# A change to a kernel

A Trainium2 kernel in Tile for eight cores. Each change is traced through the code before it is run; then its result is given, and at the end why.

## The inputs

From the reference program:

~~~python
D_MODEL = 1024
BATCH = 1
SEQ = 256
DEPTH = 2
GRID_W = 64
CTX_LEN = 256
D_FF = 2816
N_MOD = 9
N_BRANCH = 3
FOURIER_GROUPS = 4
FOURIER_CH = 64
RET_HEADS = 6
RET_QK = 32
RET_V = 64
RET_CHUNK = 128
DIFF_HEADS = 6
DIFF_QK = 32
DIFF_V = 64
Q_BLOCK = 128
ROPE_BASE = 10000.0
EPS = 1e-6
F_W = FOURIER_GROUPS * FOURIER_CH
RET_QW = RET_HEADS * RET_QK
RET_VW = RET_HEADS * RET_V
DIFF_QW = DIFF_HEADS * 2 * DIFF_QK
DIFF_VW = DIFF_HEADS * DIFF_V
D_IN = F_W + 2 * RET_QW + 2 * RET_VW + 2 * DIFF_QW + DIFF_VW + N_BRANCH * D_MODEL
kernel_name = "hybrid_fourier_retention_diffattn_dit"
_drawn_inputs = setup_float32
def setup_float32(seed: int = 0) -> dict:
    key = jax.random.key(0)
    ks = jax.random.split(key, 20)
    f32 = jnp.float32
    def nrm(k, shape, scale):
        return jax.random.normal(k, shape, f32) * scale
    base_logit = jnp.log(2.0 ** (5.0 + jnp.arange(RET_HEADS, dtype=f32)) - 1.0)
    return {
        "x": nrm(ks[0], (BATCH, SEQ, D_MODEL), 1.0),
        "c": nrm(ks[1], (BATCH, D_MODEL), 1.0),
        "ctx": nrm(ks[2], (BATCH, CTX_LEN, D_MODEL), 1.0),
        "c_ctx": nrm(ks[3], (D_MODEL,), 1.0),
        "w_ada": nrm(ks[4], (DEPTH, D_MODEL, N_MOD * D_MODEL), 0.5 * D_MODEL ** -0.5),
        "b_ada": nrm(ks[5], (DEPTH, N_MOD * D_MODEL), 0.02),
        "norm_g": 1.0 + nrm(ks[6], (DEPTH, 3, D_MODEL), 0.02),
        "ffn_w1": nrm(ks[7], (DEPTH, 2, D_MODEL, D_FF), D_MODEL ** -0.5),
        "ffn_w3": nrm(ks[8], (DEPTH, 2, D_MODEL, D_FF), D_MODEL ** -0.5),
        "ffn_w2": nrm(ks[9], (DEPTH, 2, D_FF, D_MODEL), D_FF ** -0.5),
        "w_in": nrm(ks[10], (DEPTH, D_MODEL, D_IN), D_MODEL ** -0.5),
        "ret_decay_logit": base_logit + nrm(ks[11], (DEPTH, 2, RET_HEADS), 0.01),
        "diff_lambda": nrm(ks[12], (DEPTH, 4, DIFF_QK), 0.1),
        "diff_subln": 1.0 + nrm(ks[13], (DEPTH, DIFF_V), 0.02),
        "w_branch_f": nrm(ks[14], (DEPTH, F_W, D_MODEL), F_W ** -0.5),
        "w_branch_r": nrm(ks[15], (DEPTH, RET_VW, D_MODEL), RET_VW ** -0.5),
        "w_branch_d": nrm(ks[16], (DEPTH, DIFF_VW, D_MODEL), DIFF_VW ** -0.5),
        "w_out": nrm(ks[17], (DEPTH, D_MODEL, D_MODEL), D_MODEL ** -0.5),
        "final_g": 1.0 + nrm(ks[18], (D_MODEL,), 0.02),
    }
def setup_float32(seed=0):
    import zlib
    import numpy as np
    out = dict(_drawn_inputs(seed))
    spreads = {}
    factors = {'norm_g': 5.538, 'diff_subln': 26.972, 'final_g': 8.547}
    for name, (base, spread) in spreads.items():
        noise = np.random.default_rng([zlib.crc32(name.encode()), seed]).standard_normal(out[name].shape)
        drawn = base * np.exp(spread * noise) if base else spread * noise
        out[name] = jnp.asarray(drawn.astype(out[name].dtype))
    for name, factor in factors.items():
        out[name] = (out[name] * factor).astype(out[name].dtype)
    return out
def setup_inputs():
    return {k: jnp.asarray(v).astype(jnp.bfloat16) for k, v in setup_float32(0).items()}
~~~

## The kernel

This version passes the check below. Parts that the changes do not touch are left out, as marked.

~~~python
import math
import numpy as np
import ml_dtypes
from concourse import mybir, bass
ALL = ("core_a", "core_b", "hbm")
D = 1024
# ... lines 7 to 14 stand in the diff
        "w_branch_f": (None, None, ALL),
        "w_branch_r": (None, None, ALL),
        "w_branch_d": (None, None, ALL),
        "w_out": (None, ALL, None),
    }
def _tables():
    L = 256
    order = np.array([32 * s + 16 * t + q for t in range(2) for s in range(8) for q in range(16)])
    pos = order.astype(np.float64)
    inv_r = 10000.0 ** (-np.arange(0, 32, 2) / 32.0)
    inv_a = 10000.0 ** (-np.arange(0, 16, 2) / 16.0)
    rows = (order // 64).astype(np.float64)
    cols = (order % 64).astype(np.float64)
# ... lines 28 to 40 left out
    big = np.concatenate([tabA, tabB, tabC, delta.reshape(128, 512)], 1).astype(np.float32)
    ang = 2 * np.pi * np.outer(order, order) / L
    cl = np.cos(ang) / 16.0
    sl = -np.sin(ang) / 16.0
    lt = np.stack([cl.reshape(2, 128, L), sl.reshape(2, 128, L)], 0)
    lt = lt.transpose(2, 0, 1, 3).reshape(128, 4 * L)
    angc = 2 * np.pi * np.outer(np.arange(64), np.arange(64)) / 64
    cc, sc = np.cos(angc) / 8.0, np.sin(angc) / 8.0
    cst = np.concatenate(
        [np.concatenate([cc[:, 32 * h:32 * h + 32], sc[:, 32 * h:32 * h + 32]], 1) for h in range(2)], 1
    )
    ident = np.eye(128)
    sel = np.tile(np.eye(16), (8, 1))
# ... lines 54 to 60 stand in the diff
    f16 = mybir.dt.float16
    f32 = mybir.dt.float32
    AF = mybir.ActivationFunctionType
    ALU = mybir.AluOpType
    AX = mybir.AxisListType
    G = [list(range(8))]
    V, S, T, P = nc.vector, nc.scalar, nc.tensor, nc.gpsimd
# ... lines 68 to 77 stand in the diff
    def wdma(out, in_):
        i = nc.sync.dma_start(out=out, in_=in_)
        ins_ = i.ins if hasattr(i, "ins") else i
        if len(chain) >= DEPTH:
            tc.add_manual_dep(ins_, chain[-DEPTH].name,
                              mybir.DependencyInfo(mybir.DependencyClass.Sync, mybir.DependencyReason.DATA),
                              reason="pace weight loads")
        chain.append(ins_)
        return i
    def nm(b):
        uid[0] += 1
        return f"{b}_{uid[0]}"
    with tc.sbuf_pool(name="const", bufs=1) as cp, tc.sbuf_pool(name="wts", bufs=1) as wp, \
            tc.sbuf_pool(name="act", bufs=2) as ap, tc.psum_pool(name="ps", bufs=8) as pp:
        def ps(dt=f32):
            return pp.tile([128, 512 if dt == f32 else 1024], dt, name=nm("ps"), tag="ps")
        def at(shape, dt, tag, bufs=2):
            return ap.tile(shape, dt, name=nm(tag), tag=tag, bufs=bufs)
# ... lines 96 to 116 stand in the diff
        ident = small[:, 0:128]
        blk = small[:, 128:256]
# ... lines 119 to 128 stand in the diff
            w = wp.tile([128, 8, n], bf, name=f"wada{l}_{p}", tag=f"wada{p}" if p in (0, 4) else "wadam", bufs=1 if p in (0, 4) else 2)
            src = ins["w_ada"][l].rearrange("(k p) f -> p k f", p=128)
            if p < 4:
                src = src[:, :, 2048 * p:2048 * (p + 1)][:, :, bass.ds(pid * 256, 256)]
            else:
# ... lines 134 to 153 stand in the diff
            W["ffn", l, f] = (w1, w3, w2)
        def load_mix(l):
            wm = wp.tile([128, 8, 640], bf, name=f"wm{l}", tag="wm", bufs=1)
            src = ins["w_in"][l].rearrange("(k p) f -> p k f", p=128)
            def seg(dst, base, n, total, idx):
                wdma(wm[:, :, dst:dst + n], src[:, :, base:base + total][:, :, bass.ds(idx * n, n)])
# ... lines 160 to 164 left out
            seg(448, 0, 64, 256, pid // 2)
# ... lines 166 to 171 left out
            for w0, n, rows, nme in ((8, 2, 128, "w_branch_f"), (0, 4, 96, "w_branch_r"), (4, 4, 96, "w_branch_d")):
                bsrc = ins[nme][l].rearrange("(r a c) n -> a r c n", a=n, c=16)
                for a in range(n):
                    wdma(wb[0:rows, w0 + a, :], bsrc[a])
            wo = wp.tile([128, D], bf, name=f"wo{l}", tag="wo", bufs=1)
            wdma(wo[:], ins["w_out"][l])
            W["mix", l] = (wm, wg, wb, wo)
        def prep_mix(l):
            wm = W["mix", l][0]
            for k in range(0, 8, 4):
                ks = slice(k, k + 4)
                for (s0, d0, grp, hw) in ((0, 128, 4, 16), (64, 192, 8, 8), (320, 256, 8, 8)):
                    a = wm[:, ks, s0:s0 + grp * hw].rearrange("p k (g h) -> p k g h", h=hw)
                    b = wm[:, ks, d0:d0 + grp * hw].rearrange("p k (g h) -> p k g h", h=hw)
# ... lines 186 to 193 stand in the diff
        tabA, tabB, tabC = big[:, 0:256], big[:, 256:512], big[:, 512:768]
        delta = big[:, 768:1280]
        cst = ct([128, 64], bf, "cst")
        wdma(cst[:], cst_d[:, bass.ds((pid % 2) * 64, 64)])
        wdma(small[:, 400:1424], small_d[:, 400:1424])
        lg_raw = ct([128, 4, 1], bf, "lg_raw")
        wdma(lg_raw[:], ins["ret_decay_logit"].rearrange("l d h -> (l d) h")[:, bass.ds(hd, 1)].partition_broadcast(128))
        lv = ct([128, 256], bf, "lv")
# ... lines 202 to 207 stand in the diff
        load_ffn(1, 0)
# ... lines 209 to 229 stand in the diff
                mods[l, s] = ct([128, 9, 8], f32, f"mods{l}{s}")
        def ada(l, plist):
            np_ = sum(2 if p < 4 else 1 for p in plist)
            pt = ps()
            i = 0
            for p in plist:
                for a in range(2 if p < 4 else 1):
                    for k in range(8):
                        T.matmul(pt[:, 4 * i:4 * i + 4], lhsT=wada[l, p][:, k, 128 * a:128 * a + 128],
                                 rhs=sc[:, k, :], start=(k == 0), stop=(k == 7))
                    i += 1
            mine = at([128, 2 * np_], f32, f"mmine{np_}", 1)
            pv4 = pt[:, 0:4 * np_].rearrange("p (i h s) -> p i h s", h=2, s=2)
            mv = mine[:].rearrange("p (i s) -> p i s", s=2)
            V.tensor_copy(mv, pv4[:, :, 0, :])
            V.tensor_tensor(out=mv, in0=mv, in1=pv4[:, :, 1, :], op=ALU.add)
            every = at([128, 8, 2 * np_], f32, f"mall{np_}", 1)
            with tc.collective(replica_groups=G, shared_outs=[every[:]], sems=1, stream="m") as cc:
                inc = cc.remote_dma_broadcast_einops(every[:], mine[:], remote_sem=cc.sems[0], repeat="R p f -> S p R f")
                cc.wait_inc(cc.sems[0], inc, acquire=[every[:]])
            ev = every[:].rearrange("p r (i s) -> p r i s", s=2)
            bias = bg if l == 0 else bg2
            i = 0
            for p in plist:
                for s in range(2):
                    if p < 4:
                        V.tensor_tensor(
                            out=mods[l, s][:, 2 * p:2 * p + 2, :].rearrange("p j k -> p (j k)").rearrange("p (r a) -> p r a", a=2),
                            in0=ev[:, :, i:i + 2, s],
                            in1=bias[:, 16 * p:16 * p + 16].rearrange("p (r a) -> p r a", a=2), op=ALU.add)
                    else:
                        V.tensor_tensor(out=mods[l, s][:, 8, :], in0=ev[:, :, i, s], in1=bias[:, 64:72], op=ALU.add)
                i += 2 if p < 4 else 1
        Acoef, Gcoef = {}, {}
        def derive_A(l, n):
            for s in range(2):
                a = ct([128, 8], f32, f"A{l}{n}{s}")
# ... lines 267 to 272 stand in the diff
                a = ct([128, 8], f32, f"G{l}{n}{s}")
# ... lines 274 to 287 stand in the diff
        def norm_stats(s, A):
# ... lines 289 to 308 stand in the diff
            w = 512 if hl else 256
            hb = at([128, 512], f16, f"hb{s}", 1)
            hv = hb[:, 0:256].rearrange("p (k t) -> p k t", k=8)
            if hl:
                V.tensor_tensor(out=xn[:], in0=xn[:], in1=bk(B), op=ALU.add)
                V.tensor_copy(hv, xn[:])
                V.tensor_tensor(out=hb[:, 256:512].rearrange("p (k t) -> p k t", k=8), in0=xn[:], in1=hv, op=ALU.subtract)
            else:
                V.tensor_tensor(out=hv, in0=xn[:], in1=bk(B), op=ALU.add)
            hg = at([128, 8, 512], f16, f"hg{s}", 1)
            hgw = hg[:].rearrange("p r w -> p (r w)")[:, 0:8 * w].rearrange("p (r w) -> p r w", r=8)
            with tc.collective(replica_groups=G, shared_outs=[hg[:]], sems=1, stream=STR[s]) as cc:
                inc = cc.remote_dma_broadcast_einops(hgw, hb[:, 0:w], remote_sem=cc.sems[0], repeat="R p f -> S p R f")
                cc.wait_inc(cc.sems[0], inc, acquire=[hg[:]])
            return hgw.rearrange("p r (k t q) -> p k t r q", t=2, q=16)
        def send_y(s, y, hl=False):
            w = 4096 if hl else 2048
            rv = at([128, 4096], f16, f"hg{s}", 1)
            with tc.collective(replica_groups=G, shared_outs=[rv[:]], sems=1, stream=STR[s]) as cc:
                inc = cc.remote_dma_broadcast_einops(
                    rv[:, 0:w], y[:, 0:w], remote_sem=cc.sems[0], rearrange="R (S q) f -> S (R q) f")
                cc.wait_inc(cc.sems[0], inc, acquire=[rv[:]])
            return rv, w
        def residual(s, rvw, l, n):
            rv, w = rvw
            pt = ps()
# ... lines 335 to 343 left out
        def down(s, gs, wsl, hl=False, mid=None):
            y = at([128, 4096], f16, f"y{s}", 1)
            n = len(gs)
            for t in range(2):
                if t == 1 and mid is not None:
                    mid()
                for h in range(2):
                    pt = ps()
# ... lines 352 to 362 left out
        def ffn_up(s, hg, l, f):
            w1, w3, w2 = W["ffn", l, f]
            hl = l == 0 and f == 0
            nk = 16 if hl else 8
            gs, idx = [], []
            for mi, (m0, mw) in enumerate(MT):
# ... lines 369 to 382 left out
                else:
                    V.scalar_tensor_tensor(out=g[0:mw, 0:256], in0=t[0:mw, :], scalar=1.0 / 32, in1=pa[0:mw, 256:512], op0=ALU.mult, op1=ALU.mult)
                    gs.append(g[0:mw, 0:256])
                    idx.append(mi)
            return gs, (lambda i: w2[0:MT[idx[i]][1], idx[i], :]), hl
        z = ct([128, 4], f32, "z")
        za = ct([128, 4], f32, "za")
        lg = ct([128, 4], f32, "lg")
        nlg = ct([128, 4], f32, "nlg")
        lg256 = ct([128, 4], f32, "lg256")
        lam_init = [0.8 - 0.6 * math.exp(-0.3 * l) for l in range(2)]
        lvp = ct([128, 4, 32], f32, "lvp")
        lsum = ct([128, 4], f32, "lsum")
# ... lines 396 to 401 stand in the diff
            S.activation(za[:], za[:], AF.Exp)
            S.activation(za[:], za[:], AF.Ln, bias=1.0)
            V.tensor_scalar(out=lg[:], in0=z[:], scalar1=0.0, scalar2=None, op0=ALU.min)
            V.tensor_tensor(out=lg[:], in0=lg[:], in1=za[:], op=ALU.subtract)
            V.tensor_scalar(out=nlg[:], in0=lg[:], scalar1=-1.0, scalar2=None, op0=ALU.mult)
            V.tensor_scalar(out=lg256[:], in0=lg[:], scalar1=256.0, scalar2=None, op0=ALU.mult)
            lv4 = lv[:].rearrange("p (a b d) -> p a b d", b=2, d=32)
            V.tensor_tensor(out=lvp[:], in0=lv4[:, :, 0, :], in1=lv4[:, :, 1, :], op=ALU.mult)
            V.reduce_sum(lsum[:], lvp[:], axis=AX.X)
            S.activation(lsum[:], lsum[:], AF.Exp)
            l2 = lsum[:].rearrange("p (l a) -> p l a", a=2)
            V.tensor_tensor(out=nlam[:], in0=l2[:, :, 1], in1=l2[:, :, 0], op=ALU.subtract)
# ... lines 414 to 417 left out
        def decay(l):
            f_, b_ = 2 * l, 2 * l + 1
            d = at([128, 4, 256], f32, "D", 1)
            t1 = at([128, 512], f32, "ropeA", 1)
            dx = d[:, 2:4, :].rearrange("p a b -> p (a b)")
            dc = d[:, 0:2, :].rearrange("p a b -> p (a b)")
            V.tensor_scalar(out=t1[:], in0=delta, scalar1=lg[:, f_:f_ + 1], scalar2=None, op0=ALU.mult)
            V.scalar_tensor_tensor(out=t1[:], in0=delta, scalar=nlg[:, b_:b_ + 1], in1=t1[:], op0=ALU.mult, op1=ALU.min)
            S.activation(t1[:], t1[:], AF.Exp)
            V.scalar_tensor_tensor(out=dx, in0=delta, scalar=0.0, in1=t1[:], op0=ALU.is_equal, op1=ALU.add)
            t2 = at([128, 512], f32, "ropeC", 1)
            S.activation(t2[:], delta, AF.Exp, scale=lg[:, f_:f_ + 1], bias=lg256[:, f_:f_ + 1])
            S.activation(dc, delta, AF.Exp, scale=nlg[:, b_:b_ + 1], bias=lg256[:, b_:b_ + 1])
            V.tensor_tensor(out=dc, in0=dc, in1=t2[:], op=ALU.add)
            Dm[l] = d
        SCL = 32.0 ** -0.5
        def project(l, s, hg, kv):
            wm = W["mix", l][0]
            kr, kd, vt = kv
# ... lines 437 to 439 left out
            def proj(dst, col, m, lo=False):
                nk = 16 if (lo and hl) else 8
# ... lines 442 to 447 left out
            res = {}
# ... lines 449 to 458 left out
            if full:
                qa = at([32, 256], f16, f"qa{s}", 1)
                qd = at([128, 2, 256], f16, f"qd{s}", 1)
                res["qa"], res["qd"] = qa, qd
            if s == 0:
# ... lines 464 to 476 left out
                split(kd[:, :, 256:512], tcc[64:128, :])
            else:
                S.activation(kr[0:32, 0:256], pa[32:64, 0:256], AF.Copy, scale=SCL)
                if full:
                    V.tensor_copy(qa[0:32, :], pa[0:32, 0:256])
                    split(qd, pa[64:128, 0:256])
                pc = ps()
                proj(pc[64:128, 0:256], 320, 64, True)
                split(kd[:, :, 0:256], pc[64:128, 0:256])
            if not full:
                return None
            pd = ps()
            proj(pd[:, 0:256], 384, 128)
# ... lines 490 to 498 stand in the diff
            res["X"], res["uT"] = X, uT
            return res
        def gates(l, s, hg):
            wg = W["mix", l][1]
            gt = at([128, 3, 256], f32, f"gt{s}", 1)
            for b in range(3):
                pg = ps()
                for k in range(8):
# ... lines 507 to 516 stand in the diff
            fab = at([128, 128], f16, f"fab{s}", 1)
            S.copy(fab[:], fa[:, 0:128])
            fy = ps()
            n = 0
            for t in range(2):
                for j in range(2):
                    T.matmul(fy[0:32, 0:256], lhsT=fab[:, 64 * t + 32 * j:64 * t + 32 * j + 32],
                             rhs=small[:, LT + 512 * j + 256 * t:LT + 512 * j + 256 * t + 256], start=(n == 0), stop=(n == 3))
# ... lines 525 to 564 stand in the diff
            for t in range(nt):
# ... lines 566 to 577 stand in the diff
                i1 = cc.remote_dma_broadcast_einops(fg[:], fT[:], remote_sem=cc.sems[0], repeat="R (a c) t -> S (R c) a t", sizes={"a": 2, "c": 16})
                i2 = cc.remote_dma_broadcast_einops(og[:], o[:], remote_sem=cc.sems[0], repeat="R (a c) t -> S (R c) a t", sizes={"a": 8, "c": 16})
                cc.wait_inc(cc.sems[0], i1 + i2, acquire=[og[:], fg[:]])
            return og, fg
        def merge(l, s, gt, og, fg):
            wb, wo = W["mix", l][2], W["mix", l][3]
            acc = None
            for b, (w0, n, src, rows) in enumerate(((8, 2, fg, 128), (0, 4, og, 96), (4, 4, og, 96))):
                pm = ps()
                for i in range(n):
                    si = i if b < 2 else 4 + i
                    T.matmul(pm[:, 0:256], lhsT=wb[0:rows, w0 + i, :], rhs=src[0:rows, si, :], start=(i == 0), stop=(i == n - 1))
                V.scalar_tensor_tensor(out=gt[:, b, :], in0=gt[:, b, :], scalar=1.0, in1=pm[:, 0:256], op0=ALU.add, op1=ALU.mult)
            V.tensor_tensor(out=gt[:, 0, :], in0=gt[:, 0, :], in1=gt[:, 1, :], op=ALU.add)
# ... lines 592 to 605 stand in the diff
            u = ffn_up(0, hg[0], l, f)
            residual(1, rv[1], l, n)
            def nrm():
                hg[1] = norm_gather(1, *after)
            rv[0] = down(0, *u, mid=nrm)
# ... lines 611 to 661 stand in the diff
        for k in range(8):
            T.transpose(pt[0:32, 128 * k:128 * k + 128], fb[:, k, :], ident)
        ob = at([32, 1024], bf, "rT0", 1)
        V.tensor_copy(ob[:], pt[0:32, :])
        oa = at([128, 2048], bf, "y0", 1)
        with tc.collective(replica_groups=G, shared_outs=[oa[:]], sems=1, stream="x") as cc:
            inc = cc.remote_dma_broadcast_einops(oa[:], ob[:], remote_sem=cc.sems[0], repeat="R (t q) f -> S (R q) (t f)", sizes={"t": 2, "q": 16})
# ... lines 669 to 672 left out
~~~

## The check

Each version is built for the chip and then run in the instruction-level simulator with its race detector on. The run must end, and the outputs must be finite and agree with the reference within bounds. A version can fail by a data race, a semaphore race, a deadlock, NaN or inf, wrong values, a read of memory that it has not written, or a refusal by the build. The simulator fills memory that was never written with NaN and refuses most reads of bytes that still belong to an earlier tile. Tile gives a tile its slot at its first write; tiles of one tag take their slots in the order in which the code first writes them, while other ready work may be reordered; a deadlock over slots is found when the kernel is built. The race detector takes semaphore waits and drains, with what follows from them, as order. Queue order serves between TensorE's matmuls and transposes, except in the row-tile case below; on another engine it does not order a compute instruction's write after an earlier compute instruction's read, whatever the distance. It also counts as data races, when nothing orders them, two engines on one PSUM bank and 32-partition quadrant, reads included; two matmuls from different row tiles of one tiling mode into one bank and quadrant; and two Pool instructions in which different Q7 cores both read or both write the same 16 partitions, the cores being counted from each operand's start partition. A wait on an engine's compute instruction covers its earlier compute instructions. Most reads of SBUF or PSUM bytes last written under another tensor's name are refused, padding included.

## Change 1, to the kernel above

~~~diff
--- before.py
+++ after.py
@@ -7,8 +7,6 @@
 FF = 352
 def input_shard_spec():
     return {
-        "x": (None, ALL, None),
-        "ctx": (None, ALL, None),
         "ffn_w1": (None, None, None, ALL),
         "ffn_w3": (None, None, None, ALL),
         "ffn_w2": (None, None, ALL, None),
@@ -54,7 +52,11 @@
     blk = np.kron(np.eye(2), np.ones((64, 64))) / 64.0
     ones = np.ones((128, 128)) / 1024.0
     small = np.concatenate([ident, blk, ones, sel, lt], 1)
-    return big, small.astype(ml_dtypes.bfloat16), np.concatenate([cst, cst], 0).astype(ml_dtypes.bfloat16)
+    hi = np.float32(np.asarray(1e-6).astype(ml_dtypes.bfloat16))
+    eps = np.ones((2, 384))
+    eps[0, 0:128] = hi
+    eps[1, 0:128] = 1e-6 - float(hi)
+    return eps.astype(ml_dtypes.bfloat16), big, small.astype(ml_dtypes.bfloat16), np.concatenate([cst, cst], 0).astype(ml_dtypes.bfloat16)
 def kernel(tc, ins, outs):
     nc = tc.nc
     bf = mybir.dt.bfloat16
@@ -68,10 +70,11 @@
     out = outs[0]
     pid = nc.partition_id()
     hd = nc.snap(pid % 6) if hasattr(nc, "snap") else pid % 6
-    big_np, small_np, cst_np = _tables()
+    eps_np, big_np, small_np, cst_np = _tables()
     big_d = nc.inline_tensor(big_np, name="tab_big")
     small_d = nc.inline_tensor(small_np, name="tab_small")
     cst_d = nc.inline_tensor(cst_np, name="tab_cst")
+    eps_d = nc.inline_tensor(eps_np, name="tab_eps")
     uid = [0]
     chain = []
     DEPTH = 3
@@ -96,21 +99,20 @@
         def ct(shape, dt, name):
             return cp.tile(shape, dt, name=name)
         i32 = mybir.dt.int32
-        def rsqrt(src, n, tag):
-            m = at([128, n], f32, tag + "m", 1)
+        def rsqrt(m, n, tag):
             y = at([128, n], f32, tag + "y", 1)
             a = at([128, n], f32, tag + "a", 1)
-            V.tensor_scalar(out=m[:], in0=src, scalar1=1e-6, scalar2=None, op0=ALU.add)
-            V.tensor_scalar(out=a[:].bitcast(i32), in0=m[:].bitcast(i32), scalar1=1, scalar2=None, op0=ALU.arith_shift_right)
-            V.tensor_scalar(out=y[:].bitcast(i32), in0=a[:].bitcast(i32), scalar1=-1.0, scalar2=float(0x5F375A86), op0=ALU.mult, op1=ALU.add)
-            for _ in range(2):
-                V.tensor_tensor(out=a[:], in0=y[:], in1=y[:], op=ALU.mult)
-                V.scalar_tensor_tensor(out=a[:], in0=a[:], scalar=-0.5, in1=m[:], op0=ALU.mult, op1=ALU.mult)
-                V.scalar_tensor_tensor(out=y[:], in0=a[:], scalar=1.5, in1=y[:], op0=ALU.add, op1=ALU.mult)
+            V.tensor_scalar(out=y[:].bitcast(i32), in0=m.bitcast(i32), scalar1=-0.5, scalar2=float(0x5F375A86), op0=ALU.mult, op1=ALU.add)
+            V.tensor_tensor(out=a[:], in0=y[:], in1=y[:], op=ALU.mult)
+            V.tensor_tensor(out=a[:], in0=a[:], in1=m, op=ALU.mult)
+            V.scalar_tensor_tensor(out=a[:], in0=a[:], scalar=-10.0 / 3.0, in1=a[:], op0=ALU.add, op1=ALU.mult)
+            V.scalar_tensor_tensor(out=y[:], in0=a[:], scalar=5.0, in1=y[:], op0=ALU.add, op1=ALU.mult)
             return y
         rowsA = ct([128, 128], bf, "rowsA")
-        rowsB = ct([88, 128], bf, "rowsB")
+        rowsB = ct([72, 128], bf, "rowsB")
+        rowsC = ct([16, 128], bf, "rowsC")
         small = ct([128, 1424], bf, "small")
+        epst = ct([2, 384], bf, "epst")
         ident16 = ct([128, 128], f16, "ident16")
         xs = ct([32, 1024], bf, "xs_in")
         cs_ = ct([32, 1024], bf, "cs_in")
@@ -119,10 +121,6 @@
         ones = small[:, 256:384]
         sel = small[:, 384:400]
         LT = 400
-        nc.sync.dma_start(out=rowsB[72:80, :], in_=ins["c"].rearrange("o (t p) -> (o t) p", p=128))
-        nc.sync.dma_start(out=rowsB[80:88, :], in_=ins["c_ctx"].rearrange("(t p) -> t p", p=128))
-        nc.sync.dma_start(out=rowsB[0:72, :], in_=ins["b_ada"][1].rearrange("(t p) -> t p", p=128))
-        nc.scalar.dma_start(out=small[:, 0:400], in_=small_d[:, 0:400])
         wada = {}
         def load_ada(l, p):
             n = 256 if p < 4 else 128
@@ -134,20 +132,27 @@
                 src = src[:, :, 8192:9216][:, :, bass.ds(pid * 128, 128)]
             wdma(w[:], src)
             wada[l, p] = w
+        nc.sync.dma_start(out=rowsC[0:8, :], in_=ins["c"].rearrange("o (t p) -> (o t) p", p=128))
+        nc.sync.dma_start(out=rowsC[8:16, :], in_=ins["c_ctx"].rearrange("(t p) -> t p", p=128))
+        load_ada(0, 0)
+        nc.scalar.dma_start(out=small[:, 0:400], in_=small_d[:, 0:400])
+        raw = {}
+        for s, nme in ((1, "ctx"), (0, "x")):
+            raw[s] = at([128, 2, 1024], bf, f"y{s}", 1)
+            src = ins[nme][0].rearrange("(s t q) f -> t s q f", t=2, q=16)
+            for t in range(2):
+                nc.scalar.dma_start(out=raw[s][:, t, :], in_=src[t])
+        nc.sync.dma_start(out=rowsA[0:72, :], in_=ins["b_ada"][0].rearrange("(t p) -> t p", p=128))
+        nc.sync.dma_start(out=rowsA[72:120, :], in_=ins["norm_g"].rearrange("l n (t p) -> (l n t) p", p=128))
+        nc.sync.dma_start(out=rowsA[120:128, :], in_=ins["final_g"].rearrange("(t p) -> t p", p=128))
         V.tensor_copy(ident16[:], ident)
-        load_ada(0, 0)
-        nc.scalar.dma_start(out=xs[:], in_=ins["x"][0])
-        nc.scalar.dma_start(out=cs_[:], in_=ins["ctx"][0])
-        nc.scalar.dma_start(out=rowsA[0:72, :], in_=ins["b_ada"][0].rearrange("(t p) -> t p", p=128))
-        nc.scalar.dma_start(out=rowsA[72:120, :], in_=ins["norm_g"].rearrange("l n (t p) -> (l n t) p", p=128))
-        nc.scalar.dma_start(out=rowsA[120:128, :], in_=ins["final_g"].rearrange("(t p) -> t p", p=128))
         W = {}
         def load_ffn(l, f):
             w1 = wp.tile([128, 8, FF], bf, name=f"w1_{l}{f}", tag="w1", bufs=3)
             w3 = wp.tile([128, 8, FF], bf, name=f"w3_{l}{f}", tag="w3", bufs=3)
             w2 = wp.tile([128, 3, D], bf, name=f"w2_{l}{f}", tag="w2", bufs=3)
-            for w, nme in ((w1, "ffn_w1"), (w3, "ffn_w3")):
-                for k in (0, 4):
+            for k in (0, 4):
+                for w, nme in ((w1, "ffn_w1"), (w3, "ffn_w3")):
                     wdma(w[:, k:k + 4, :], ins[nme][l, f][128 * k:128 * k + 512].rearrange("(k p) f -> p k f", p=128))
             for i, r in ((0, 128), (1, 128), (2, 96)):
                 wdma(w2[0:r, i, :], ins["ffn_w2"][l, f][128 * i:128 * i + r, :])
@@ -186,8 +191,12 @@
                     for o in range(2):
                         S.copy(b[:, :, o::2, :], a[:, :, 1 - o::2, :])
         load_ffn(0, 0)
-        for p in range(1, 5):
-            load_ada(0, p)
+        load_ada(0, 1)
+        load_ada(0, 2)
+        wdma(xs[:], ins["x"][0][bass.ds(pid * 32, 32), :])
+        wdma(cs_[:], ins["ctx"][0][bass.ds(pid * 32, 32), :])
+        wdma(epst[:], eps_d[:])
+        wdma(rowsB[:], ins["b_ada"][1].rearrange("(t p) -> t p", p=128))
         load_mix(0)
         big = ct([128, 1280], f32, "big")
         wdma(big[:], big_d[:])
@@ -202,6 +211,8 @@
         wdma(lv[:], ins["diff_lambda"].rearrange("l a d -> (l a d)").partition_broadcast(128))
         sub_raw = ct([128, 2], bf, "sub_raw")
         wdma(sub_raw[64:128, :], ins["diff_subln"].rearrange("l v -> v l"))
+        load_ada(0, 3)
+        load_ada(0, 4)
         load_ffn(0, 1)
         for p in range(5):
             load_ada(1, p)
@@ -209,21 +220,25 @@
         load_mix(1)
         load_ffn(1, 1)
         bg = ct([128, 128], f32, "bg")
-        bg2 = ct([128, 88], f32, "bg2")
+        bg2 = ct([128, 72], f32, "bg2")
+        cT = ct([128, 16], f32, "cT")
         pt = ps(bf)
-        T.transpose(pt[:, 0:88], rowsB[:], ident[0:88, 0:88])
-        V.tensor_copy(bg2[:], pt[:, 0:88])
-        pt = ps(bf)
-        T.transpose(pt[:, 0:128], rowsA[:], ident)
-        V.tensor_copy(bg[:], pt[:, 0:128])
+        T.transpose(pt[:, 0:16], rowsC[:], ident[0:16, 0:16])
+        V.tensor_copy(cT[:], pt[:, 0:16])
         th = ct([128, 16], f32, "th_c")
-        S.activation(th[:], bg2[:, 72:88], AF.Tanh, scale=0.5)
-        V.scalar_tensor_tensor(out=th[:], in0=th[:], scalar=1.0, in1=bg2[:, 72:88], op0=ALU.add, op1=ALU.mult)
+        S.activation(th[:], cT[:], AF.Tanh, scale=0.5)
+        V.scalar_tensor_tensor(out=th[:], in0=th[:], scalar=1.0, in1=cT[:], op0=ALU.add, op1=ALU.mult)
         V.tensor_scalar(out=th[:], in0=th[:], scalar1=0.5, scalar2=None, op0=ALU.mult)
         sc = ct([128, 8, 4], f16, "sc")
         thv = th[:].rearrange("p (s k) -> p k s", s=2)
         V.tensor_copy(sc[:, :, 0:2], thv)
         V.tensor_tensor(out=sc[:, :, 2:4], in0=thv, in1=sc[:, :, 0:2], op=ALU.subtract)
+        fg_s = ct([128, 8], f32, "fg_s")
+        def small_params():
+            pt = ps(bf)
+            T.transpose(pt[:, 0:128], rowsA[:], ident)
+            V.tensor_copy(bg[:], pt[:, 0:128])
+            V.tensor_scalar(out=fg_s[:], in0=bg[:, 120:128], scalar1=0.375, scalar2=None, op0=ALU.mult)
         mods = {}
         for l in range(2):
             for s in range(2):
@@ -267,6 +282,8 @@
                 off = 72 + (l * 3 + n) * 8
                 V.scalar_tensor_tensor(out=a[:], in0=mods[l, s][:, 3 * n + 1, :], scalar=1.0, in1=bg[:, off:off + 8],
                                        op0=ALU.add, op1=ALU.mult)
+                if l + n > 0:
+                    V.tensor_scalar(out=a[:], in0=a[:], scalar1=0.375, scalar2=None, op0=ALU.mult)
                 Acoef[l, n, s] = (a[:], mods[l, s][:, 3 * n, :])
         def derive_G(l, n):
             for s in range(2):
@@ -274,14 +291,53 @@
                 V.tensor_scalar(out=a[:], in0=mods[l, s][:, 3 * n + 2, :], scalar1=0.5 if n == 1 else 8.0, scalar2=None, op0=ALU.mult)
                 Gcoef[l, n, s] = a[:]
         STR = ["x", "c"]
-        xT = []
-        for s, src in enumerate((xs, cs_)):
-            pt = ps(bf)
-            for k in range(8):
-                T.transpose(pt[:, 32 * k:32 * k + 32], src[:, 128 * k:128 * k + 128], ident[0:32, 0:32])
-            t = ct([128, 8, 32], f32, f"xT{s}")
-            V.tensor_copy(t[:].rearrange("p k t -> p (k t)"), pt[:, 0:256])
-            xT.append(t)
+        xT = [ct([128, 8, 32], f32, f"xT{s}") for s in range(2)]
+        def own_rows():
+            for s, src in enumerate((xs, cs_)):
+                pt = ps(bf)
+                for k in range(8):
+                    T.transpose(pt[:, 32 * k:32 * k + 32], src[:, 128 * k:128 * k + 128], ident[0:32, 0:32])
+                V.tensor_copy(xT[s][:].rearrange("p k t -> p (k t)"), pt[:, 0:256])
+        def first_stats(s):
+            ss = at([128, 2], f32, f"ss{s}", 1)
+            for t in range(2):
+                junk = at([128, 1024], bf, "rT0" if t == 0 else "aT0", 1)
+                if t == 0:
+                    S.activation(junk[:], raw[s][:, t, :], AF.Square, accum_out=ss[:, t:t + 1])
+                else:
+                    V.scalar_tensor_tensor(out=junk[:], in0=raw[s][:, t, :], scalar=1.0, in1=raw[s][:, t, :], op0=ALU.mult, op1=ALU.mult,
+                                           accum_out=ss[:, t:t + 1])
+            V.tensor_scalar(out=ss[:], in0=ss[:], scalar1=1.0 / 1024, scalar2=1e-6, op0=ALU.mult, op1=ALU.add)
+            r = rsqrt(ss[:], 2, f"r0{s}")
+            V.tensor_scalar(out=r[:], in0=r[:], scalar1=0.375, scalar2=None, op0=ALU.mult)
+            dgs = []
+            for t in range(2):
+                dg = at([128, 2, 128], f16, f"dg{s}", 2)
+                V.tensor_scalar(out=dg[:, 0, :], in0=ident, scalar1=r[:, t:t + 1], scalar2=None, op0=ALU.mult)
+                V.scalar_tensor_tensor(out=dg[:, 1, :], in0=ident, scalar=r[:, t:t + 1], in1=dg[:, 0, :], op0=ALU.mult, op1=ALU.subtract)
+                dgs.append(dg)
+            return dgs
+        def first_h(s, dg):
+            A, B = Acoef[0, 0, s]
+            hg = at([128, 8, 512], f16, f"hg{s}", 1)
+            hv = hg[:].rearrange("p r (j t) -> p (r j) t", j=2)
+            for kk in range(4):
+                pt = ps()
+                for k in (2 * kk, 2 * kk + 1):
+                    for t in range(2):
+                        for j in range(2):
+                            o = 256 * (k % 2) + 128 * t
+                            T.matmul(pt[:, o:o + 128], lhsT=raw[s][:, t, 128 * k:128 * k + 128], rhs=dg[t][:, j, :], start=(j == 0), stop=(j == 1))
+                for k in (2 * kk, 2 * kk + 1):
+                    src = pt[:, 256 * (k % 2):256 * (k % 2) + 256]
+                    t32 = at([128, 256], f32, f"ft{s}", 2)
+                    S.activation(t32[:], src, AF.Identity, scale=A[:, k:k + 1], bias=B[:, k:k + 1])
+                    if k % 2 == 0:
+                        V.tensor_copy(hv[:, k, :], t32[:])
+                    else:
+                        S.copy(hv[:, k, :], t32[:])
+                    V.tensor_tensor(out=hv[:, 8 + k, :], in0=t32[:], in1=hv[:, k, :], op=ALU.subtract)
+            return hv
         def bk(ap_):
             return ap_.unsqueeze(2).to_broadcast([128, 8, 32])
         stat = {}
@@ -289,20 +345,16 @@
             sq = at([128, 8, 32], bf, f"sq{s}", 1)
             S.activation(sq[:], xT[s][:], AF.Square)
             xa = at([128, 8, 32], f32, f"xn{s}", 1)
-            if A is not None:
-                V.tensor_tensor(out=xa[:], in0=xT[s][:], in1=bk(A), op=ALU.mult)
+            V.tensor_tensor(out=xa[:], in0=xT[s][:], in1=bk(A), op=ALU.mult)
             pt = ps()
+            T.matmul(pt[:, 0:32], lhsT=epst[:, 0:128], rhs=epst[:, 128:160], start=True, stop=False)
             for k in range(8):
-                T.matmul(pt[:, 0:32], lhsT=ones, rhs=sq[:, k, :], start=(k == 0), stop=(k == 7))
+                T.matmul(pt[:, 0:32], lhsT=ones, rhs=sq[:, k, :], start=False, stop=(k == 7))
             r = rsqrt(pt[:, 0:32], 32, f"rq{s}")
             return xa, r
-        def norm_gather(s, l, n, pre=None):
+        def norm_gather(s, l, n):
             A, B = Acoef[l, n, s]
-            if pre is None:
-                xa, r = norm_stats(s, A)
-            else:
-                xa, r = pre
-                V.tensor_tensor(out=xa[:], in0=xT[s][:], in1=bk(A), op=ALU.mult)
+            xa, r = norm_stats(s, A)
             xn = at([128, 8, 32], f32, f"gy{s}", 1)
             V.tensor_tensor(out=xn[:], in0=xa[:], in1=r[:].unsqueeze(1).to_broadcast([128, 8, 32]), op=ALU.mult)
             hl = l == 0 and n < 2
@@ -396,6 +448,9 @@
         nlam = ct([128, 2], f32, "nlam")
         subl = ct([128, 2], f32, "subl")
         def aux():
+            pt = ps(bf)
+            T.transpose(pt[:, 0:72], rowsB[:], ident[0:72, 0:72])
+            V.tensor_copy(bg2[:], pt[:, 0:72])
             V.tensor_copy(z[:], lg_raw[:].rearrange("p a o -> p (a o)"))
             V.tensor_scalar(out=za[:], in0=z[:], scalar1=-1.0, scalar2=None, op0=ALU.mult)
             V.tensor_tensor(out=za[:], in0=za[:], in1=z[:], op=ALU.min)
@@ -490,9 +545,9 @@
             X = at([128, 256], f32, f"X{s}", 1)
             gh = at([64, 256], f32, f"gh{s}", 1)
             S.activation(X[0:64, :], pd[0:64, 0:256], AF.Tanh, scale=0.5)
-            S.activation(gh[:], pd[0:64, 0:256], AF.Copy, scale=0.5)
+            S.activation(gh[:], pd[0:64, 0:256], AF.Copy, scale=0.1875)
             V.scalar_tensor_tensor(out=X[0:64, :], in0=X[0:64, :], scalar=1.0, in1=gh[:], op0=ALU.add, op1=ALU.mult)
-            V.memset(X[64:128, :], 1.0)
+            V.memset(X[64:128, :], 0.375)
             V.tensor_scalar(out=X[64:128, :], in0=X[64:128, :], scalar1=subl[64:128, l:l + 1], scalar2=None, op0=ALU.mult)
             uT = at([128, 256], f16, f"uT{s}", 1)
             V.tensor_copy(uT[64:128, :], pd[64:128, 0:256])
@@ -507,10 +562,8 @@
                     T.matmul(pg[:, 0:256], lhsT=wg[:, k, b, :], rhs=hg[:, k], start=(k == 0), stop=(k == 7))
                 S.activation(gt[:, b, :], pg[:, 0:256], AF.Tanh, scale=0.5)
             return gt
-        def heads(l, s, res, kv):
-            kr, kd, vt = kv
-            qa, qd, X, uT = res["qa"], res["qd"], res["X"], res["uT"]
-            nt = 4 if s == 0 else 2
+        def fourier(s, res):
+            uT = res["uT"]
             fa = ps()
             for t in range(2):
                 T.matmul(fa[:, 64 * t:64 * t + 64], lhsT=uT[64:128, 128 * t:128 * t + 128], rhs=cst[64:128, :], start=True, stop=True)
@@ -525,40 +578,66 @@
                     n += 1
             fT = at([32, 256], f16, f"fT{s}", 1)
             S.copy(fT[:], fy[0:32, 0:256])
-            aT = at([128, nt, 256], f16, f"aT{s}", 1)
+            res["fT"] = fT
+        def scores(l, s, res, kv):
+            kr, kd, vt = kv
+            qa, qd = res["qa"], res["qd"]
+            nt = 4 if s == 0 else 2
             nk = 128 * nt
+            mx = at([128, 4], f32, f"mx{s}", 1)
+            sm = at([128, 4], f32, f"sm{s}", 1)
+            prs = []
+            pairs = ((0, 0), (1, 0), (0, 1)) if l == 0 else ((0, 0),)
             for qt in range(2):
-                pr = at([128, 2, nk], f16, f"pr{s}", 1)
-                mx = at([128, 2], f32, f"mx{s}", 2)
-                sm = at([128, 2], f32, f"sm{s}", 2)
-                pss = []
+                pr = at([128, 2, nk], f16, f"pr{s}", 2)
+                if nt == 2:
+                    b = ps()
+                    dst = [b[:, 0:256], b[:, 256:512]]
+                else:
+                    dst = [ps()[:], ps()[:]]
                 for m in range(2):
                     p0 = 64 + 32 * m
-                    sp = ps()
-                    pairs = ((0, 0), (1, 0), (0, 1)) if l == 0 else ((0, 0),)
                     for i, (qi, ki) in enumerate(pairs):
-                        T.matmul(sp[:, 0:nk], lhsT=qd[p0:p0 + 32, qi, 128 * qt:128 * qt + 128], rhs=kd[p0:p0 + 32, ki, 0:nk],
+                        T.matmul(dst[m], lhsT=qd[p0:p0 + 32, qi, 128 * qt:128 * qt + 128], rhs=kd[p0:p0 + 32, ki, 0:nk],
                                  start=(i == 0), stop=(i == len(pairs) - 1), tile_position=(p0, 0))
-                    V.reduce_max(mx[:, m:m + 1], sp[:, 0:nk], axis=AX.X)
-                    pss.append(sp)
-                V.tensor_scalar(out=mx[:], in0=mx[:], scalar1=-SCL, scalar2=None, op0=ALU.mult)
+                c = 2 * qt
+                if nt == 2:
+                    V.reduce_max(mx[:, c:c + 2], b[:].rearrange("p (m k) -> p m k", m=2), axis=AX.X)
+                else:
+                    for m in range(2):
+                        V.reduce_max(mx[:, c + m:c + m + 1], dst[m], axis=AX.X)
+                V.tensor_scalar(out=mx[:, c:c + 2], in0=mx[:, c:c + 2], scalar1=-SCL, scalar2=None, op0=ALU.mult)
                 for m in range(2):
-                    S.activation(pr[:, m, :], pss[m][:, 0:nk], AF.Exp, scale=SCL, bias=mx[:, m:m + 1], accum_out=sm[:, m:m + 1])
-                V.reciprocal(sm[:], sm[:])
-                V.tensor_scalar(out=sm[:, 1:2], in0=sm[:, 1:2], scalar1=nlam[:, l:l + 1], scalar2=None, op0=ALU.mult)
-                a = at([128, nk], f16, f"a{s}", 2)
-                V.tensor_scalar(out=pr[:, 0, :], in0=pr[:, 0, :], scalar1=sm[:, 0:1], scalar2=None, op0=ALU.mult)
-                V.scalar_tensor_tensor(out=a[:], in0=pr[:, 1, :], scalar=sm[:, 1:2], in1=pr[:, 0, :], op0=ALU.mult, op1=ALU.add)
-                tp = ps(f16)
-                for t in range(nt):
-                    T.transpose(tp[:, 128 * t:128 * t + 128], a[:, 128 * t:128 * t + 128], ident16[:])
-                S.copy(aT[:, :, 128 * qt:128 * qt + 128], tp[:, 0:nk].rearrange("p (t q) -> p t q", q=128))
+                    S.activation(pr[:, m, :], dst[m], AF.Exp, scale=SCL, bias=mx[:, c + m:c + m + 1], accum_out=sm[:, c + m:c + m + 1])
+                prs.append(pr)
             rT = at([128, nt, 256], bf, f"rT{s}", 1)
             d = Dm[l]
-            for t in range(nt):
+            for t in range(0, nt, 2):
                 rp = ps()
-                T.matmul(rp[:, 0:256], lhsT=kr[0:32, 128 * t:128 * t + 128], rhs=qa[0:32, :], start=True, stop=True)
-                V.tensor_tensor(out=rT[:, t, :], in0=rp[:, 0:256], in1=d[:, (4 - nt) + t, :], op=ALU.mult)
+                for u in (0, 1):
+                    T.matmul(rp[:, 256 * u:256 * u + 256], lhsT=kr[0:32, 128 * (t + u):128 * (t + u) + 128], rhs=qa[0:32, :], start=True, stop=True)
+                V.tensor_tensor(out=rT[:, t:t + 2, :], in0=rp[:].rearrange("p (a b) -> p a b", a=2), in1=d[:, (4 - nt) + t:(6 - nt) + t, :], op=ALU.mult)
+            res["prs"], res["sm"], res["rT"] = prs, sm, rT
+        def weigh(l, s, res):
+            nt = 4 if s == 0 else 2
+            prs, sm = res["prs"], res["sm"]
+            aT = at([128, nt, 256], f16, f"aT{s}", 1)
+            for qt in range(2):
+                c = 2 * qt
+                V.reciprocal(sm[:, c:c + 2], sm[:, c:c + 2])
+                dg = at([128, 2, 128], f16, f"dg{s}", 2)
+                V.tensor_scalar(out=dg[:, 0, :], in0=ident16[:], scalar1=sm[:, c:c + 1], scalar2=None, op0=ALU.mult)
+                V.tensor_scalar(out=dg[:, 1, :], in0=ident16[:], scalar1=sm[:, c + 1:c + 2], scalar2=nlam[:, l:l + 1], op0=ALU.mult, op1=ALU.mult)
+                tp = ps()
+                for t in range(nt):
+                    for m in range(2):
+                        T.matmul(tp[:, 128 * t:128 * t + 128], lhsT=prs[qt][:, m, 128 * t:128 * t + 128], rhs=dg[:, m, :], start=(m == 0), stop=(m == 1))
+                S.copy(aT[:, :, 128 * qt:128 * qt + 128], tp[:, 0:128 * nt].rearrange("p (t q) -> p t q", q=128))
+            res["aT"] = aT
+        def values(s, res, kv):
+            vt = kv[2]
+            nt = 4 if s == 0 else 2
+            rT, aT = res["rT"], res["aT"]
             po = ps()
             for t in range(nt):
                 T.matmul(po[0:64, 0:256], lhsT=vt[:, t, 0:64], rhs=rT[:, t, :], start=(t == 0), stop=(t == nt - 1))
@@ -566,12 +645,16 @@
                 T.matmul(po[64:128, 0:256], lhsT=vt[:, t, 64:128], rhs=aT[:, t, :], start=(t == 0), stop=(t == nt - 1))
             sq = at([128, 256], bf, f"osq{s}", 1)
             S.activation(sq[:], po[:, 0:256], AF.Square)
+            res["po"], res["sq"] = po, sq
+        def readout(s, res):
+            po, X, fT = res["po"], res["X"], res["fT"]
             pq = ps()
-            T.matmul(pq[:, 0:256], lhsT=blk, rhs=sq[:], start=True, stop=True)
+            T.matmul(pq[:, 0:256], lhsT=epst[:, 0:128], rhs=epst[:, 128:384], start=True, stop=False)
+            T.matmul(pq[:, 0:256], lhsT=blk, rhs=res["sq"][:], start=False, stop=True)
+            V.tensor_tensor(out=X[:], in0=X[:], in1=po[:, 0:256], op=ALU.mult)
             rs = rsqrt(pq[:, 0:256], 256, "ro")
-            V.tensor_tensor(out=rs[:], in0=rs[:], in1=X[:], op=ALU.mult)
             o = at([128, 256], f16, f"o{s}", 1)
-            V.tensor_tensor(out=o[:], in0=rs[:], in1=po[:, 0:256], op=ALU.mult)
+            V.tensor_tensor(out=o[:], in0=rs[:], in1=X[:], op=ALU.mult)
             og = at([128, 8, 256], f16, f"y{s}", 1)
             fg = at([128, 2, 256], f16, f"fgx{s}", 1)
             with tc.collective(replica_groups=G, shared_outs=[og[:], fg[:]], sems=1, stream=STR[s]) as cc:
@@ -592,14 +675,17 @@
             mx = at([128, 256], f16, f"mixd{s}", 1)
             V.tensor_tensor(out=mx[:], in0=gt[:, 0, :], in1=gt[:, 2, :], op=ALU.add)
             return down(s, [mx[:]], lambda i: wo[:])
-        pre = [norm_stats(i, None) for i in (0, 1)]
+        hg, rv = {}, {}
+        dgc = first_stats(1)
+        small_params()
         ada(0, [0])
         derive_A(0, 0)
-        hg, rv = {}, {}
-        for s in (1, 0):
-            hg[s] = norm_gather(s, 0, 0, pre[s])
-        def pair(l, f, n, after, mid=None):
+        hg[1] = first_h(1, dgc)
+        dgx = first_stats(0)
+        def pair(l, f, n, after, mid=None, xh=None):
             u = ffn_up(1, hg[1], l, f)
+            if xh is not None:
+                hg[0] = xh()
             rv[1] = down(1, *u)
             if mid is not None:
                 mid()
@@ -611,51 +697,64 @@
             residual(0, rv[0], l, n)
             hg[0] = norm_gather(0, *after)
         def ada_rest():
-            ada(0, [1, 2, 3, 4])
+            ada(0, [1, 2])
             derive_G(0, 0)
             derive_A(0, 1)
             derive_G(0, 1)
-            derive_A(0, 2)
-            derive_G(0, 2)
+            own_rows()
             aux()
             decay(0)
             prep_mix(0)
-        def ada_next():
-            ada(1, [0, 1, 2, 3, 4])
-            for n in range(3):
-                derive_A(1, n)
-                derive_G(1, n)
-            decay(1)
         def kv_tiles():
             return (at([32, 512], f16, "kr", 1), at([128, 2, 512], f16, "kd", 1), at([128, 4, 128], f16, "vt", 1))
-        pair(0, 0, 0, (0, 1), ada_rest)
+        pair(0, 0, 0, (0, 1), ada_rest, lambda: first_h(0, dgx))
         kv = kv_tiles()
         r, gt, og = {}, {}, {}
         r[1] = project(0, 1, hg[1], kv)
-        og[1] = heads(0, 1, r[1], kv)
+        ada(0, [3, 4])
+        derive_A(0, 2)
+        derive_G(0, 2)
+        scores(0, 1, r[1], kv)
+        fourier(1, r[1])
         r[0] = project(0, 0, hg[0], kv)
+        weigh(0, 1, r[1])
+        values(1, r[1], kv)
+        scores(0, 0, r[0], kv)
         gt[1] = gates(0, 1, hg[1])
-        og[0] = heads(0, 0, r[0], kv)
+        og[1] = readout(1, r[1])
+        fourier(0, r[0])
+        ada(1, [0, 1, 2])
         gt[0] = gates(0, 0, hg[0])
+        weigh(0, 0, r[0])
+        values(0, r[0], kv)
+        og[0] = readout(0, r[0])
         rv[1] = merge(0, 1, gt[1], *og[1])
         rv[0] = merge(0, 0, gt[0], *og[0])
+        ada(1, [3, 4])
+        for n in range(3):
+            derive_A(1, n)
+            derive_G(1, n)
         residual(1, rv[1], 0, 1)
         hg[1] = norm_gather(1, 0, 2)
         residual(0, rv[0], 0, 1)
         hg[0] = norm_gather(0, 0, 2)
-        pair(0, 1, 2, (1, 0), ada_next)
+        pair(0, 1, 2, (1, 0), lambda: decay(1))
         pair(1, 0, 0, (1, 1), lambda: prep_mix(1))
         kv = kv_tiles()
         project(1, 1, hg[1], kv)
         r = project(1, 0, hg[0], kv)
-        og = heads(1, 0, r, kv)
+        scores(1, 0, r, kv)
+        fourier(0, r)
         gt = gates(1, 0, hg[0])
+        weigh(1, 0, r)
+        values(0, r, kv)
+        og = readout(0, r)
         rv = merge(1, 0, gt, *og)
         residual(0, rv, 1, 1)
         h = norm_gather(0, 1, 2)
         u = ffn_up(0, h, 1, 1)
         residual(0, down(0, *u), 1, 2)
-        xn, rr = norm_stats(0, bg[:, 120:128])
+        xn, rr = norm_stats(0, fg_s[:])
         fb = at([128, 8, 32], bf, "fb", 1)
         V.tensor_tensor(out=fb[:], in0=xn[:], in1=rr[:].unsqueeze(1).to_broadcast([128, 8, 32]), op=ALU.mult)
         pt = ps(bf)
~~~

### Trace

1. Hunks in order.
 - `input_shard_spec`: `x`, `ctx` become unsharded.
 - `_tables`: adds `eps` [2,384] bf16; `eps_d` is added.
 - `rsqrt`: takes `m`, one cubic step, no "m" tile.
 - `rowsB` is 72 rows; new `rowsC`, `epst`.
 - Loads: `raw[s]` on tags y0/y1; wada, xs, cs, rowsB reordered.
 - `cT`, `small_params`, `fg_s`; `bg2` 72 wide.
 - `derive_A`: a 0.375 factor.
 - `own_rows`, `first_stats` (junk on rT0/aT0, tag dg), `first_h` (tags hg, ft, one PSUM bank per two k).
 - `norm_stats`: an eps matmul joins the group.
 - `aux`: transposes rowsB. `project`: constants 0.1875 and 0.375.
 - `heads` is split into `fourier`, `scores`, `weigh`, `values`, `readout`; score banks, `pr` bufs and `dg` change.
 - Driver: `ada` is split into [0], [1,2], [3,4] and [0,1,2], [3,4]; new call order.

2. Does the unsharded `x` reach the right rows? `xs` reads `bass.ds(pid * 32, 32)`, the former shard. `raw[s][:, t, :]` takes "(s t q) f -> t s q f", so partition 16s+q of half t holds token 32s+16t+q, which is `order`. Closed.

3. Is `rsqrt` scaled consistently? With a = m·y², the code gives y(a² − 10/3·a + 5), which is 8/3 of the third-order step 15/8 − 10/8·a + 3/8·a². The missing 0.375 appears in `first_stats` (`r`), in `derive_A` for l+n>0, in `fg_s`, and in X as 0.1875 = 0.5·0.375 and `memset(..., 0.375)`. A(0,0) is left unscaled and is paired with the scaled `r` of `first_stats`. The residual error after a 3.4 % seed is about 1e-4, under bf16 resolution. Each VectorE instruction takes at most one PSUM input (`m`). Closed.

4. Is epsilon right? `epst[:, 0:128]` holds hi and lo, the rhs columns 128.. are ones, so the K=2 product adds hi+lo = 1e-6. It carries start=True, and the `ones` matmuls have start=False. K=2 and K=128 are different tiling modes at row 0, in queue order. `wdma(epst[:], eps_d[:])` writes both rows before any reader. Closed.

5. Does `first_h` build the same layout? `hv` is "p r (j t) -> p (r j) t": index k takes the high part, 8+k the low part, 256 tokens each in order t, s, q. The old return had 16 k-blocks with tokens in t, r, q. For kk=0 the bank gets k=0 at columns 0 and 128, k=1 at 256 and 384; each pair j=0,1 closes before the next start clears bits, so data survives. kk=3 handles k=6,7 likewise. ScalarE alone reads the bank afterwards. The indexing inside `ffn_up` is among the left-out lines.

6. Slot reuse of `y1`/`y0`: `raw[1]` is last read by `first_h(1)`, ahead of `down(1)`; `raw[0]` by `xh()`, ahead of `down(0)`. `dg` has two buffers and two live tiles per s. `junk` on rT0/aT0 is 2048 bytes, the size of the later tiles there. Closed.

7. Weight loads: can wadam (2 slots) deadlock? (0,1),(0,2) fill it; (0,3) needs `ada(0,[1,2])` in `ada_rest`. What `ada_rest` reads (xs, cs_, rowsB, lg_raw, lv, sub_raw, big, wm) is queued before `load_ada(0, 3)`. (1,1) takes the slot of (0,2). (1,2) needs `ada(0,[3,4])`, and (1,3) needs `ada(1,[0,1,2])`, which itself needs only up to (1,2). The chain is acyclic.

8. Are modulations ready? `ada(0,[1,2])` fills rows 2 to 5: G(0,0) reads 2, A(0,1) reads 3 and 4, G(0,1) reads 5. [3,4] fills 6 to 8 before A(0,2). `bg2` is written in `aux` before any `ada(1, ...)`. Closed.

9. PSUM slots: `po` of stream 1 lives from `values(1)` to `readout(1)`, across six tiles of `scores(0,0)` and three of `gates`. Slots come from a free pool, and the releasing multiply `X*po` needs no new tile. No cycle is shown.

10. Score banks. For s=1, nt=2 and the code takes `b = ps()` with `dst = [b[:, 0:256], b[:, 256:512]]`. One tile is [128,512] f32 = 2048 bytes, exactly one bank. First trip qt=0, m=0: p0=64, K=32 rows, M=128, `tile_position=(64, 0)`, writing columns 0:256 on partitions 0-127. At l=0 that is three matmuls. Then m=1: p0=96, `tile_position=(96, 0)`, same mode (32 rows), writing columns 256:512 of the same bank on the same four quadrants.

11. Does anything order the m=1 matmuls after the m=0 ones? Between them stands no reader, wait or drain: the `reduce_max` over `b` comes after both. The operands `qd` and `kd` were written beforehand by `project` and are covered by waits for the m=0 matmuls. The tracker gives two TensorE instructions queue order only, and that does not serve across row tiles. The Trainium skill's "PSUM — Partial Sum Buffer" states that different row tiles may not access one bank at the same time, that software must synchronise them, and that such writes were measured to raise a collision. Disjoint columns do not help, as the bank and quadrant are what count.

12. Which calls reach it? `scores(0, 1, r[1], kv)` runs once, with qt=0 and qt=1 both exposed. The removed `heads` took `sp = ps()` inside the m loop, so each row tile had its own bank; the nt=4 branch, `[ps()[:], ps()[:]]`, still does. `scores(0,0)` and `scores(1,0)` are therefore clean. Other shared banks: `rp` takes two K=32 matmuls both from row 0, one row tile; `tp` in `weigh` and the banks of `first_h` use K=128.

13. Remaining places. `weigh` folds 1/sum and `nlam` into the diagonals, with one open group at a time in `tp`. `readout` writes X in place after `project`. Net SBUF growth is about 1.6 KB (mainly dg, epst and pr against the removed a and m tiles); the total cannot be formed from the printed lines.

14. Weighing: step 10 is certain on every schedule, since two adjacent matmul streams from row tiles 64 and 96 enter one bank with no wait between. The values would otherwise be expected to agree. The forecast is a data race reported at the first context-stream scores.

Verdict before the run: it fails with a data race (chance of passing: 5 in 100).

### Result

The version failed with a data race.

~~~text
concourse.bass_interp.WorkerRaceCondition: Worker process crashed during simulation: 1 (exit code 1), 2 (exit code 1), 3 (exit code 1), 4 (exit code 1), 5 (exit code 1), 6 (exit code 1), 7 (exit code 1), 8 (exit code 1)
Worker 1 raised bass_rust.PsumBankConflict: PSUM bank conflict (core 0): PE WRITE(ps_127_1231) and the earlier PE WRITE(ps_127_1231) both use PSUM bank 1, partitions 0-31, and nothing orders them: the earlier instruction is PE instruction #1066 and engine PE is only synchronized with PE instructions through #990. PSUM collision: two Tensor Engine matmuls from different row tiles (stationary operands at SBUF partitions 64 and 96, tiling mode 32x128) write the same PSUM bank quadrant (partitions 0-127 and 0-127) without ordering. The PE array runs different row tiles of one tiling mode concurren [cut]
Prior Instruction I-1234 :  PE Matmult out=[dt.float32@ps_127_1231_set:[[512, 128], [1, 256]]] in=[dt.float16@kd_108_1104_set+66048:[[1024, 32], [1, 256]], dt.float16@qd1_115_1139_set+32768:[[512, 32], [1, 128]]] start_tensor_calc=False stop_tensor_calc=True tile_size=(32, 128) tile_position=(64, 0) ldweights=False  layer=timed_kernel
Current Instruction I-1235 :  PE Matmult out=[dt.float32@ps_127_1231_set+256:[[512, 128], [1, 256]]] in=[dt.float16@kd_108_1104_set+98304:[[1024, 32], [1, 256]], dt.float16@qd1_115_1139_set+49152:[[512, 32], [1, 128]]] start_tensor_calc=True stop_tensor_calc=False tile_size=(32, 128) tile_position=(96, 0) ldweights=False  layer=timed_kernel
Prior Instruction Traceback:
File "kernel.py", line 717, in kernel
scores(0, 1, r[1], kv)
File "kernel.py", line 601, in scores
T.matmul(dst[m], lhsT=qd[p0:p0 + 32, qi, 128 * qt:128 * qt + 128], rhs=kd[p0:p0 + 32, ki, 0:nk],
~~~

## Trying a fix

Steps 10 and 11 found this fault: I-1234 from row tile (64, 0) and I-1235 from (96, 0) both write `ps_127_1231`, bank 1, the second at offset 256, in `scores(0, 1, r[1], kv)`. Each row tile needs its own bank again.

~~~diff
--- before.py
+++ after.py
@@ -591,9 +591,5 @@
             for qt in range(2):
                 pr = at([128, 2, nk], f16, f"pr{s}", 2)
-                if nt == 2:
-                    b = ps()
-                    dst = [b[:, 0:256], b[:, 256:512]]
-                else:
-                    dst = [ps()[:], ps()[:]]
+                dst = [ps()[:, 0:nk], ps()[:, 0:nk]]
                 for m in range(2):
                     p0 = 64 + 32 * m
@@ -602,9 +598,6 @@
                                  start=(i == 0), stop=(i == len(pairs) - 1), tile_position=(p0, 0))
                 c = 2 * qt
-                if nt == 2:
-                    V.reduce_max(mx[:, c:c + 2], b[:].rearrange("p (m k) -> p m k", m=2), axis=AX.X)
-                else:
-                    for m in range(2):
-                        V.reduce_max(mx[:, c + m:c + m + 1], dst[m], axis=AX.X)
+                for m in range(2):
+                    V.reduce_max(mx[:, c + m:c + m + 1], dst[m], axis=AX.X)
                 V.tensor_scalar(out=mx[:, c:c + 2], in0=mx[:, c:c + 2], scalar1=-SCL, scalar2=None, op0=ALU.mult)
                 for m in range(2):
~~~

Both streams now give row tiles 64 and 96 separate live PSUM tiles, hence separate banks, and each maximum covers exactly its own `nk` columns. The context call takes four score banks in place of two, out of eight; each pair is freed by its two `Exp` without needing a further PSUM tile, so no slot cycle appears. SBUF is unchanged. The remaining risk is a fault later than PE instruction #1066 that the stop hid, or a value out of bounds from the one-step `rsqrt`. Chance of passing: 87 in 100.

The patched version passed the check.

The pass confirms that the shared score bank was the only fault the check finds, and bears out the slot forecast; no chip run was made. The patch cures the fault. It gives up the packed context banks and their joint `reduce_max`. "Each row tile needs its own bank again" is too strong: a wait between the maps would also serve. Separate banks need not mean four either: one bank per `m` holding both `qt` keeps the row tiles apart with two.

## Why change 1 failed

The deciding rule stands in the Trainium skill's "PSUM — Partial Sum Buffer": different row tiles of one tiling mode may not write one bank and quadrant unordered, disjoint columns included. Before the change, `sp = ps()` inside the m loop of `heads` protected these lines.

The hazard is real on the chip too: that page reports error 1004 at four or more columns per matmul, and these write 256.

The trace in hindsight. The forecast was right, and steps 10 to 12 decided it. Recounted: 512 × 4 = 2048 bytes, three matmuls per m at l == 0. Step 12's claim that the nt=4 branch is clean is borne out, since the patched version keeps one bank per map there. Step 5 left the indexing in `ffn_up` to unprinted lines, and step 13 could not form the SBUF total. The pass of the patched version settles both for the check, along with the slot orders of steps 6, 7 and 9, as the patch touches only `scores`.

To carry over. When a change packs several matmul outputs into one PSUM bank, compare the start partitions of their operands: matmuls from different row tiles of one tiling mode (32 or 64 rows) that would write one bank and quadrant need separate banks, or a wait or an explicit drain between them, even with disjoint columns.
